# A change to a kernel

A Trainium2 kernel in raw Bass. Each change is traced through the code before it is run; then its result is given, and at the end why.

## The inputs

From the reference program:

~~~python
D_MODEL = 2048
BATCH = 1
SEQ = 256
DEPTH = 1
MIX_WIDTH = D_MODEL
ATTN_WIDTH = MIX_WIDTH // 2
CONV_WIDTH = MIX_WIDTH - ATTN_WIDTH
N_HEADS = 8
HEAD_DIM = ATTN_WIDTH // N_HEADS
QK_DIM = HEAD_DIM // 2
CONV_K = 3
D_FF = ((8 * D_MODEL + 3 * 256 - 1) // (3 * 256)) * 256
N_BUCKETS = 32
MAX_DISTANCE = 128
Q_BLOCK = 128
NORM_EPS = 1e-6
SUBLN_EPS = 1e-5
IN_COLS = 3 * ATTN_WIDTH + 3 * CONV_WIDTH
N_META = 16
HEAD_DIM_2 = 64
RWKV_HEADS = 16
RWKV_WIDTH = RWKV_HEADS * HEAD_DIM_2
FOX_HEADS = 16
FOX_WIDTH = FOX_HEADS * HEAD_DIM_2
DECAY_LORA = 96
AAA_LORA = 96
GATE_LORA = 256
D_FF_2 = -(-8 * D_MODEL // (3 * 256)) * 256
RMS_EPS = 1e-6
GN_EPS = 64e-5
ATTN_SCALE = HEAD_DIM_2 ** -0.5
RWKV_SPLITS = (RWKV_WIDTH, 2 * RWKV_WIDTH, 3 * RWKV_WIDTH,
               3 * RWKV_WIDTH + DECAY_LORA, 3 * RWKV_WIDTH + DECAY_LORA + AAA_LORA)
RWKV_COLS = 3 * RWKV_WIDTH + DECAY_LORA + AAA_LORA + GATE_LORA
FOX_SPLITS = (FOX_WIDTH, 2 * FOX_WIDTH, 3 * FOX_WIDTH)
def setup_inputs(seed=0):
    out = dict(first_inputs(seed))
    for name, value in second_inputs(seed + 1).items():
        if name != "x":
            out[name + "_2"] = value
    return out
def setup_inputs(seed=0):
    import zlib
    import numpy as np
    out = dict(_drawn_inputs(seed))
    spreads = {}
    factors = {'lambda_q1': 3.548,
     'lambda_q2': 56.63,
     'norm1_g_2': 2.999,
     'rwkv_w2_2': 8.0,
     'rwkv_a0_2': 7.363,
     'rwkv_k_k_2': 64.0,
     'rwkv_k_a_2': 5.288,
     'rwkv_gn_w_2': 30.381,
     'rwkv_gn_b_2': 64.0,
     'fox_q_norm_g_2': 8.0,
     'fox_k_norm_g_2': 8.0,
     'norm2_g_2': 8.0}
    for name, (base, spread) in spreads.items():
        noise = np.random.default_rng([zlib.crc32(name.encode()), seed]).standard_normal(out[name].shape)
        drawn = base * np.exp(spread * noise) if base else spread * noise
        out[name] = __import__('jax').numpy.asarray(drawn.astype(out[name].dtype))
    for name, factor in factors.items():
        out[name] = (out[name] * factor).astype(out[name].dtype)
    return out
~~~

## The kernel

This version passes the check below. Parts that the changes do not touch are left out, as marked.

~~~python
import math
from contextlib import ExitStack
import numpy as np
import concourse.bass as bass
from concourse import mybir
P = 128
D = 2048
SEQ = 256
META = 16
TOK = META + SEQ
KT = D // P
FF = 5632
FT = FF // P
HEADS = 8
HD = 128
QK = 64
# ... lines 17 to 19 left out
CT = 1024 // P
LANES = 16
RHD = 64
LORA = 96
RWKV_COLS = 3 * 1024 + 2 * LORA + 256
FOX0 = RWKV_COLS
# ... lines 26 to 31 stand in the diff
MASKED = -1e30
DECAY_SCALE = -math.exp(-0.5)
RMS_EPS = 1e-6
SUBLN_EPS = 1e-5
# ... lines 36 to 40 left out
AX = mybir.AxisListType.X
def constants():
# ... lines 43 to 54 left out
    def sums(n):
# ... lines 56 to 90 left out
class Order:
    def __init__(self, sem, steps):
        self.sem, self.steps, self.next = sem, {s: n + 1 for n, s in enumerate(steps)}, 0
        assert len(self.steps) == len(steps)
    def did(self, step):
        self.next += 1
        assert self.steps[step] == self.next, (step, self.steps[step], self.next)
        return self.sem, 1
    def after(self, step):
        return self.sem, self.steps[step]
class Linear:
# ... lines 102 to 107 stand in the diff
        self.t1 = first_tile + iters * tiles_per_iter
def transformer_pair_kernel(nc, a, out, table_at):
    ctx = ExitStack()
    with ctx:
        sb = lambda name, shape, dt=F32: ctx.enter_context(nc.sbuf_tensor(name, shape, dt))
        sem = lambda name: ctx.enter_context(nc.semaphore(name))
        w_raw = sb("w_raw", [P, RAW, UNIT_K, UNIT_C])
        w_hi = sb("w_hi", [P, 2, UNIT_K, UNIT_C], F32R)
        w_lo = sb("w_lo", [P, 2, UNIT_K, UNIT_C], F32R)
        act_hi = sb("act_hi", [P, KT, TOK], F32R)
        act_lo = sb("act_lo", [P, KT, TOK], F32R)
# ... lines 119 to 121 left out
        T = {n: tab[:, b:e] for n, (b, e) in table_at.items() if e <= n_tab}
        vec = sb("vec", [P, 2, P])
        rstd = sb("rstd", [P, TOK])
        inv = sb("inv", [P, TOK])
        ones = sb("ones", [P, P])
        lam = sb("lam", [P, 8])
        lam_in = sb("lam_in", [P, 4, QK])
        small = sb("small", [P, 64])
        small2 = sb("small2", [RHD, 2, TOK])
# ... lines 131 to 133 left out
        psum = ctx.enter_context(nc.psum_tensor("psum", [P, 8, 512], F32))
# ... lines 135 to 142 left out
        line_dram = nc.dram_tensor("bias_lines", [HEADS, P, SEQ + P], F32, kind="Internal").ap()
        ident = T["ident"]
        G_PRE, G_POST, G_FPRE, G_FPOST, G_CONV, W_CONV, G_SUBLN = 0, 16, 32, 48, 64, 72, 96
        (G_N1, G_N2, V_A0, V_KK, V_KA, V_RK, V_GNW, V_GNB, MU_RKV, MU_W, MU_A, MU_G, G_FQ,
         G_FK) = 0, 16, 32, 40, 48, 56, 64, 72, 80, 104, 105, 106, 108, 109
        def va(col):
            return vec[:, 0, col:col + 1]
        def vb(col):
            return vec[:, 1, col:col + 1]
        X = slice(META, TOK)
        def cols(w, kt0, col, step, width=UNIT_C):
            v = w.rearrange("(k p) n -> p k n", p=P)
            def src(i):
# ... lines 156 to 161 stand in the diff
                return v[:, bass.ds(i, 1), :, col:col + UNIT_C].rearrange("p i k n -> p (i k) n")
            return src
        w_in, w_out, w_down = a["w_in"][0], a["w_out"][0], a["w_down"][0]
        w_in2, w_o2 = a["w_in_2"][0], a["w_o_2"][0]
# ... lines 166 to 174 stand in the diff
            ("down", 11, [rows(w_down, c * UNIT_C) for c in range(4)], 0),
            ("rkv", 6, [cols(w_in2, k, 0, UNIT_C) for k in full], 4),
            ("lora", 1, [cols(w_in2, k, 3072, 0, 448) for k in full], 4),
            ("fox", 6, [cols(w_in2, k, FOX0, UNIT_C) for k in full], 4),
            ("gates", 8, [cols(w_in2, k, GATE0, UNIT_C) for k in full], 4),
            ("branch", 4, [cols(w, k, 0, UNIT_C) for w in (w_a2, w_b2) for k in (0, 4)], 8),
            ("w_o", 4, [cols(w_o2, k, 0, UNIT_C) for k in full], 4),
# ... lines 182 to 194 stand in the diff
        extra_ready = [sem(f"extra_ready{n}") for n in range(RAW)]
        hi_ready = sem("hi_ready")
        lo_ready = sem("lo_ready")
        unit_used = sem("unit_used")
        acc_done = sem("acc_done")
        acc_free = sem("acc_free")
        act_hi_ready = sem("act_hi_ready")
        act_lo_ready = sem("act_lo_ready")
# ... lines 203 to 249 left out
        def unit_mm(lin, i, s, tiles, k0, tok, start, stop, first_of_bank=None):
# ... lines 251 to 253 left out
            for m, (dst, c, wd, place) in enumerate(tiles):
                if start and place is not None and place >= 0:
                    wait(pe, acc_free, lin.t0 + lin.tiles * i + place - 3)
                for k in range(UNIT_K):
                    w1, w0 = w_hi[:, s % 2, k, c:c + wd], w_lo[:, s % 2, k, c:c + wd]
                    x1, x0 = act_hi[:, k0 + k, tok], act_lo[:, k0 + k, tok]
# ... lines 260 to 262 left out
                    mm = pe.matmul(dst, w0, x1, start=False, stop=stop and k == UNIT_K - 1,
                                   skip_group_check=True)
                if m == len(tiles) - 1:
                    mm.then_inc(unit_used, 1)
                elif stop and place != -1:
                    mm.then_inc(acc_done, 1)
        def wait_tile(lin, i, g, m):
            if m == 3:
# ... lines 271 to 277 stand in the diff
                    f()
        def stream_act(lin, hooks={}, after_unit={}):
            def body(i):
                for s in range(len(lin.units)):
# ... lines 282 to 287 left out
        def stream_dve(lin, evac, hooks={}):
# ... lines 289 to 303 left out
        def stream_pe(lin, tok, hooks={}, widths=(P,) * 4, ks=None):
# ... lines 305 to 307 left out
            def body(i):
                for s in range(n):
                    run_hooks(hooks, i, s)
                    g, k = divmod(s, size)
                    c = np.cumsum((0,) + widths)
                    tiles = [(psum[0:widths[m], m, 0:ntok], int(c[m]), widths[m], 4 * g + m)
                             for m in range(4)]
                    if lin.extra:
                        tiles = [(psum[0:96, 4, 0:ntok], UNIT_C - 96, 96, -1)] + tiles
# ... lines 317 to 322 stand in the diff
                body(i, 1)
                body(i + 1, 0)
            body(steps - 2, 1)
            body(steps - 1, 0)
        def down_act(lin, act_base):
            def body(i, slot):
                if isinstance(i, int) and i < 2:
                    nc.scalar.wait_ge(unit_used, lin.u0)
                else:
                    nc.scalar.wait_ge(unit_used, lin.u0 + 4 * (i - 1))
                if isinstance(i, int) and i == 0:
                    nc.scalar.wait_ge(*hid_ready(lin))
                nc.scalar.activation(act_hi[:, 4 * slot:4 * slot + 4, X], hid[:, bass.ds(4 * i, 4), :],
                                     ACT.Copy).then_inc(act_hi_ready, 1)
# ... lines 337 to 370 left out
        def take_tiles(lin, i, g, dst, op1=None):
# ... lines 372 to 377 left out
            def evac(i, g):
                if g == 0:
                    take_tiles(lin, i, 0, lambda m: gate_n[:, m])
                else:
                    take_tiles(lin, i, 1, lambda m: up_n[:, m])
                    nc.vector.wait_ge(silu_done, n + i + 1)
                    nc.vector.wait_ge(acc_free, lin.t0 + 8 * i + 8)
                    nc.vector.tensor_tensor(hid[:, bass.ds(4 * i, 4), :], gate_s, up_n, ALU.mult) \
                        .then_inc(hid_done, 1)
# ... lines 387 to 417 left out
        def norm_inv(name, tok, bank=4):
            n = tok.stop - tok.start
            def f():
                nc.vector.wait_ge(mean_done, NORM[name] + 1)
                nc.vector.tensor_scalar(inv[:, tok], psum[:, bank, 0:n], 1.0 / D, RMS_EPS,
                                        ALU.mult, ALU.add).then_inc(var_done, 1)
                nc.vector.wait_ge(var_done, NORM[name] + 1)
                nc.vector.reciprocal(inv[:, tok], inv[:, tok]).then_inc(inv_done, 1)
            return f
        def norm_rstd(name, tok):
            def f():
                nc.scalar.wait_ge(inv_done, NORM[name] + 1)
                nc.scalar.activation(rstd[:, tok], inv[:, tok], ACT.Sqrt).then_inc(rstd_done, 1)
            return f
        ACT_BASE, at = {}, 0
        for n in ("w_in", "w_out", "ffn", "down", "rkv", "branch", "w_o", "ffn2", "down2"):
            ACT_BASE[n] = at
# ... lines 435 to 440 stand in the diff
            nc.scalar.activation(act_hi[:, k, tok], src, ACT.Copy,
                                 scale=1.0 if gain is None else gain).then_inc(act_hi_ready, 1)
        def part_lo(name, src, k, tok, gain=None):
            nc.vector.wait_ge(act_hi_ready, ACT_BASE[name] + k + 1)
            hi = act_hi[:, k, tok].bitcast(F32)
# ... lines 446 to 452 left out
        def parts_wait(name, units=4, per=4):
# ... lines 454 to 517 left out
        lines_out, bias_loaded = sem("lines_out"), [sem("bias_loaded0"), sem("bias_loaded1")]
# ... lines 519 to 629 left out
        def start_sp_lines():
            nc.sync.wait_ge(*start_dve.after(("line", HEADS - 1)))
            nc.sync.dma_start(line_dram[:, :, 0:SEQ + P - 1].rearrange("h p n -> p h n"), lines) \
                .then_inc(lines_out, 16)
        proj = area(0, 6 * CT, SEQ)
        q_t, k_t, v_t, gb_t, gc_t, hc_t = (proj[:, CT * n:CT * (n + 1)] for n in range(6))
        v_tok = area(12288, 2, 1024)
        bias = area(14336, 2, SEQ)
        s_buf = area(14848, 2, 768)
        e_buf = area(16384, 2, 768)
        wt_buf = area(17920, 2, 384)
        H = HEADS
        at_pe_steps = [("v", n) for n in range(4)]
        at_act_steps = [("v", n) for n in range(4)]
        at_dve_steps = []
        for i in range(H + 1):
            at_pe_steps += [("scores", i)] * (i < H)
            at_pe_steps += [("wt", i - 1), ("o", i - 1)] * (i > 0)
# ... lines 648 to 685 stand in the diff
                            r = slice(c * QK, (c + 1) * QK)
                            n = P * (b + 1)
                            mm = pe.matmul(psum[:, 2 * (i % 2) + c, P * b:P * b + n],
# ... lines 689 to 734 stand in the diff
                    if i >= 2:
                        s.wait_ge(*at_dve.after(("w", i - 2)))
                    for r in range(4):
                        b, c = divmod(r, 2)
                        n = P * (b + 1)
                        col = slice(2 * P * b + c * n, 2 * P * b + (c + 1) * n)
                        mm = s.activation(e_buf[:, i % 2, col], s_buf[:, i % 2, col], ACT.Exp,
# ... lines 742 to 868 stand in the diff
                for s, src in enumerate(lin.units):
                    u = lin.u0 + n * i + s
                    w = src(i)
                    wait(nc.sync, lo_ready, 2 * (u - RAW + 1))
                    nc.sync.dma_start(w_raw[:, s % RAW, :, :], w).then_inc(raw_ready[s % RAW], 16)
# ... lines 874 to 877 left out
        def down_sp(lin):
            def body(i):
                for s, src in enumerate(lin.units):
                    w = src(i)
                    nc.sync.wait_ge(lo_ready, 2 * (lin.u0 + 4 * i + s - RAW + 1))
                    nc.sync.dma_start(w_raw[:, s % RAW, :, :], w).then_inc(raw_ready[s % RAW], 16)
            with nc.sync.Fori(0, lin.iters) as i:
                body(i)
        def down_copy(lin):
            for m in range(KT):
                s, last = m // 4, m | 1
# ... lines 889 to 895 stand in the diff
        BLOCK2_IN = ("rkv", lambda k: vb(G_N1 + k), ALL)
        def take(lin, i, g, dst, tok, widths=(P,) * 4):
            n = tok.stop - tok.start
            for m in range(4):
                wait_tile(lin, i, g, m)
                w = widths[m]
                nc.vector.tensor_tensor(dst(m)[0:w], psum[0:w, m, 0:n], rstd[0:w, tok], ALU.mult) \
                    .then_inc(acc_free, 1)
# ... lines 904 to 1246 left out
                v.tensor_scalar(kf, a_t, 1.0, vb(V_KA + j), ALU.subtract, ALU.mult).then_inc(*D_("t1"))
# ... lines 1248 to 1489 left out
                v.tensor_scalar(fmx, fmx, -1.0, None, ALU.mult).then_inc(*D_("neg"))
# ... lines 1491 to 1609 left out
        def branch_evac(i, g):
# ... lines 1611 to 1613 left out
            for m in range(4):
                wait_tile(lin, i, g, m)
                dst = merged[:, bass.ds(4 * i + m, 1), :] if g == 0 else gated[:, m:m + 1]
                v.tensor_tensor(dst, psum[:, m:m + 1, 0:SEQ], gates[:, bass.ds(KT * g + 4 * i + m, 1), :],
                                ALU.mult).then_inc(acc_free, 1)
            if g == 1:
                v.wait_ge(acc_free, lin.t0 + 8 * i + 8)
                part = merged[:, bass.ds(4 * i, 4), :]
                v.tensor_tensor(part, part, gated, ALU.add).then_inc(merged_done, 1)
        def add_evac(i, g):
            lin, v = L["w_o"], nc.vector
            for m in range(4):
                wait_tile(lin, i, g, m)
                t = res[:, bass.ds(4 * i + m, 1), X]
                v.tensor_tensor(t, psum[:, m:m + 1, 0:SEQ], t, ALU.add).then_inc(acc_free, 1)
        def down2_add():
            lin = L["down2"]
            for m in range(KT):
                s, last = m // 4, m | 1
# ... lines 1633 to 1639 stand in the diff
            return acc_free, L["down2"].t1
        y_out = area(0, 2, D)
        end_pe, end_cp, stored = sem("end_pe"), [sem("end_act"), sem("end_dve")], sem("stored")
        def end_pe_work():
            for n in range(8):
                b, g = divmod(n, 4)
# ... lines 1646 to 1651 left out
        def end_copy(which):
            for n in range(which, 8, 2):
                b, g = divmod(n, 4)
                dst = y_out[:, b, g * 512:(g + 1) * 512]
                if which:
                    nc.vector.wait_ge(end_pe, n + 1)
                    nc.vector.tensor_copy(dst, psum[:, n, :]).then_inc(end_cp[1], 1)
                else:
                    nc.scalar.wait_ge(end_pe, n + 1)
                    nc.scalar.activation(dst, psum[:, n, :], ACT.Copy).then_inc(end_cp[0], 1)
# ... lines 1662 to 1667 left out
        block = ctx.enter_context(nc.Block())
        @block.sync
        def _(sp):
# ... lines 1671 to 1677 stand in the diff
            stream_sp(L["rkv"])
            stream_sp(L["lora"])
            rwkv_sp()
            stream_sp(L["fox"])
# ... lines 1682 to 1686 left out
            end_sp()
        @block.tensor
        def _(pe):
# ... lines 1690 to 1696 stand in the diff
            down_pe(L["down"], ACT_BASE["down"])
            post_pe(1)
            stream_pe(L["rkv"], ALL, both(parts_wait("rkv"), {3: [norm_mean("n1", ALL)]}))
# ... lines 1700 to 1710 left out
        def _(act):
            start_act_work()
            act.wait_ge(*start_dve.after("vec"))
            for k in range(KT):
                if k % 2 == 0:
                    act.wait_ge(*start_dve.after(("x", k)))
# ... lines 1717 to 1723 stand in the diff
                       ffn_silu(L["ffn"], 0))
            down_act(L["down"], ACT_BASE["down"])
            post_act(1, "fpost", L["down"].t1 - KT, *BLOCK2_IN)
# ... lines 1727 to 1732 left out
            act.wait_ge(acc_free, L["gates"].t1)
# ... lines 1734 to 1750 left out
        def _(v):
            start_dve_work()
            for k in range(KT):
                part_lo("w_in", res[:, k, X], k, X, va(G_PRE + k))
            lin = L["w_in"]
            def to_proj(i, g):
                if isinstance(i, int) and i == 0:
                    v.wait_ge(rstd_done, NORM["pre"] + 1)
                    v.wait_ge(lines_out, 16)
# ... lines 1760 to 1766 stand in the diff
            evac = ffn_evac(L["ffn"], 0)
            def ffn_take(i, g):
                if isinstance(i, int) and i == 0 and g == 0:
                    v.wait_ge(rstd_done, NORM["fpre"] + 1)
                evac(i, g)
# ... lines 1772 to 1775 left out
            def to_z(first, widths=(P,) * 4):
                def evac(i, g):
                    if first == 0 and isinstance(i, int) and i == 0:
                        v.wait_ge(rstd_done, NORM["n1"] + 1)
                    take(L["lora" if first else "rkv"], i, g,
                         lambda m: z[:, bass.ds(first + 4 * i + m, 1), 1:ZP], ALL, widths)
# ... lines 1782 to 1836 left out
~~~

## The check

Each version is built for the chip and then run in the instruction-level simulator with its race detector on. The run must end, and the outputs must be finite and agree with the reference within bounds. A version can fail by a data race, a semaphore race, a deadlock, NaN or inf, wrong values, a read of memory that it has not written, or a refusal by the build. The simulator fills memory that was never written with NaN and refuses most reads of bytes that still belong to an earlier tile.

## Change 1, to the kernel above

~~~diff
--- before.py
+++ after.py
@@ -26,6 +26,9 @@
 GATE0 = RWKV_COLS + 3 * 1024 + LANES
 UNIT_K = 4
 UNIT_C = 512
+SIDE_K = 8
+SIDE_C = 256
+SIDE_BANK = 6
 RAW = 4
 LAMBDA_INIT = 0.2
 ARENA = 19400
@@ -102,6 +105,7 @@
     def __init__(self, iters, units, first_unit, first_tile, tiles_per_iter):
         self.iters, self.units = iters, units
         self.u0, self.t0, self.tiles = first_unit, first_tile, tiles_per_iter
+        self.d0, self.whole = 0, True
         self.width = units[0](0).shape[2]
         self.extra = None
         self.u1 = first_unit + iters * len(units)
@@ -156,6 +160,11 @@
                 c = bass.ds(col + step * i, width) if step else slice(col, col + width)
                 return v[:, kt0:kt0 + UNIT_K, c]
             return src
+        def halves(w, blocks):
+            v = w.rearrange("(k p) n -> p k n", p=P)
+            def src(s):
+                return lambda i: v[:, 8 * s:8 * s + 8, blocks[i]:blocks[i] + SIDE_C]
+            return [src(0), src(1)]
         def rows(w, col):
             v = w.rearrange("(i k p) n -> p i k n", p=P, k=UNIT_K)
             def src(i):
@@ -166,9 +175,11 @@
         w_a2, w_b2, w_gu2, w_down2 = (a["w_branch_a_2"][0], a["w_branch_b_2"][0],
                                       a["w_gate_up_2"][0], a["w_down_2"][0])
         full = range(0, KT, UNIT_K)
-        W_OUT_K = (8, 12, 0, 4)
+        W_OUT_K = (0, 4, 8, 12)
+        CONV_BLOCKS = [4096 + SIDE_C * n for n in range(8)] + [3072 + SIDE_C * n for n in range(4)]
         plan = [
-            ("w_in", 12, [cols(w_in, k, 0, UNIT_C) for k in full], 4),
+            ("w_in", 6, [cols(w_in, k, 0, UNIT_C) for k in full], 4),
+            ("conv", 12, halves(w_in, CONV_BLOCKS), 2),
             ("w_out", 4, [cols(w_out, k, 0, UNIT_C) for k in W_OUT_K], 4),
             ("ffn", 11, [cols(a["w_gate"][0], k, 0, UNIT_C) for k in full]
              + [cols(a["w_up"][0], k, 0, UNIT_C) for k in full], 8),
@@ -182,13 +193,15 @@
             ("ffn2", 11, [cols(w_gu2, k, c, UNIT_C) for c in (0, FF) for k in full], 8),
             ("down2", 11, [rows(w_down2, c * UNIT_C) for c in range(4)], 0),
         ]
-        L, u, t = {}, 0, 0
+        L, u, t, d = {}, 0, 0, 0
         for name, iters, units, tiles in plan:
-            L[name] = Linear(iters, units, u, t, tiles)
-            u, t = L[name].u1, L[name].t1
+            lin = L[name] = Linear(iters, units, u, t, tiles)
+            lin.d0, lin.whole = d, tiles != 2
+            u, t = lin.u1, lin.t1
             if tiles == 0:
                 t += KT
-                L[name].t1 = t
+                lin.t1 = t
+            d += (lin.t1 - lin.t0) // 4 * 3 if lin.whole else (lin.t1 - lin.t0) // 2
         L["lora"].extra = [cols(w_in2, k, GATE0 - LANES, 0, 64) for k in full]
         L["lora"].width = UNIT_C
         raw_ready = [sem(f"raw_ready{n}") for n in range(RAW)]
@@ -271,7 +284,7 @@
                 size = len(lin.units) * 4 // max(lin.tiles, 4)
                 nc.vector.wait_ge(unit_used, lin.u0 + len(lin.units) * i + size * (g + 1))
             else:
-                nc.vector.wait_ge(acc_done, lin.t0 // 4 * 3 + lin.tiles // 4 * 3 * i + 3 * g + m + 1)
+                nc.vector.wait_ge(acc_done, lin.d0 + lin.tiles // 4 * 3 * i + 3 * g + m + 1)
         def run_hooks(hooks, i, s):
             if isinstance(i, int) and i == 0:
                 for f in hooks.get(s, ()):
@@ -317,6 +330,81 @@
                     k0 = ks[s] if ks else UNIT_K * k
                     unit_mm(lin, i, s, tiles, k0, tok, k == 0, k == size - 1)
             repeat(nc.tensor, lin.iters, body)
+        def side_view(t, n):
+            return t[:, n].rearrange("p k c -> p (k c)").rearrange("p (k c) -> p k c", c=SIDE_C)
+        def side_sp(lin):
+            for i in range(lin.iters):
+                for s in range(2):
+                    u = lin.u0 + 2 * i + s
+                    nc.sync.wait_ge(lo_ready, 2 * (u - RAW + 1))
+                    nc.sync.dma_start(side_view(w_raw, u % RAW), lin.units[s](i)) \
+                        .then_inc(raw_ready[u % RAW], 16)
+        def side_hi(lin, u, h):
+            if h == 0:
+                nc.scalar.wait_ge(raw_ready[u % RAW], 16 * (u // RAW + 1))
+                nc.scalar.wait_ge(unit_used, u - 1)
+            nc.scalar.activation(w_hi[:, u % 2, 2 * h:2 * h + 2], w_raw[:, u % RAW, 2 * h:2 * h + 2],
+                                 ACT.Copy).then_inc(hi_ready, 1)
+        def side_lo(lin, u, h):
+            nc.vector.wait_ge(hi_ready, 2 * u + h + 1)
+            nc.vector.tensor_tensor(w_lo[:, u % 2, 2 * h:2 * h + 2], w_raw[:, u % RAW, 2 * h:2 * h + 2],
+                                    w_hi[:, u % 2, 2 * h:2 * h + 2].bitcast(F32),
+                                    ALU.subtract).then_inc(lo_ready, 1)
+        def side_mm(lin, u, q, tok):
+            pe, i, (m, part) = nc.tensor, (u - lin.u0) // 2, divmod(q, 2)
+            s = (u - lin.u0) % 2
+            if q == 0:
+                pe.wait_ge(lo_ready, 2 * u + 2)
+            if s == 0 and part == 0:
+                pe.wait_ge(acc_free, lin.t0 + 2 * i + m - 1)
+            hi, lo = side_view(w_hi, u % 2), side_view(w_lo, u % 2)
+            dst = psum[:, SIDE_BANK + m, 0:tok.stop - tok.start]
+            for k in range(4 * part, 4 * part + 4):
+                w1, w0 = hi[:, k, m * P:(m + 1) * P], lo[:, k, m * P:(m + 1) * P]
+                x1, x0 = act_hi[:, SIDE_K * s + k, tok], act_lo[:, SIDE_K * s + k, tok]
+                last = s == 1 and k == SIDE_K - 1
+                pe.matmul(dst, w1, x1, start=s == 0 and k == 0, stop=False, skip_group_check=True)
+                pe.matmul(dst, w1, x0, start=False, stop=False, skip_group_check=True)
+                mm = pe.matmul(dst, w0, x1, start=False, stop=last, skip_group_check=True)
+            if q == 3:
+                mm.then_inc(unit_used, 1)
+            elif s == 1 and q == 1:
+                mm.then_inc(acc_done, 1)
+        def side_pe(lin, tok):
+            for u in range(lin.u0, lin.u1):
+                for q in range(4):
+                    side_mm(lin, u, q, tok)
+                    yield
+        def side_act(lin):
+            side_hi(lin, lin.u0, 0)
+            side_hi(lin, lin.u0, 1)
+            for u in range(lin.u0, lin.u1):
+                for q in range(4):
+                    if q < 2 and u + 1 < lin.u1:
+                        side_hi(lin, u + 1, q)
+                    yield
+        def side_dve(lin, evac):
+            side_lo(lin, lin.u0, 0)
+            side_lo(lin, lin.u0, 1)
+            for u in range(lin.u0, lin.u1):
+                i, s = divmod(u - lin.u0, 2)
+                for q in range(4):
+                    if q == 0 and s == 0 and i > 0:
+                        nc.vector.wait_ge(unit_used, u)
+                        evac(i - 1, 1)
+                    if q in (1, 2) and u + 1 < lin.u1:
+                        side_lo(lin, u + 1, q - 1)
+                    if q == 3 and s == 1:
+                        nc.vector.wait_ge(acc_done, lin.d0 + i + 1)
+                        evac(i, 0)
+                    yield
+            nc.vector.wait_ge(unit_used, lin.u1)
+            evac(lin.iters - 1, 1)
+        def beside(side):
+            def go(n=None):
+                while n != 0 and next(side, "end") != "end":
+                    n = n and n - 1
+            return go
         def down_steps(eng, steps, body):
             body(0, 0)
             with eng.Fori(1, steps - 2, 2) as i:
@@ -435,6 +523,7 @@
             at += L[n].iters if n.startswith("down") else KT
         PREV = {"w_out": "w_in", "ffn": "w_out", "rkv": "down", "branch": "gates", "w_o": "branch",
                 "ffn2": "w_o"}
+        PREV["w_out"] = "conv"
         def part_hi(name, src, k, tok, gain=None):
             if k == 0 and name in PREV:
                 nc.scalar.wait_ge(unit_used, L[PREV[name]].u1)
@@ -648,38 +737,36 @@
             at_act_steps += [("exp", i)] * (i < H)
             at_act_steps += [("wt", i - 1), ("o", i - 1), ("osq", i - 1)] * (i > 0)
             if i < H:
-                at_dve_steps += [(n, i) for n in ("s0", "s", "max0", "max", "neg", "conv1", "conv2",
+                at_dve_steps += [(n, i) for n in ("s0", "s", "max0", "max", "neg",
                                                   "rsum", "rlam", "t0", "t", "w0", "w")]
-        at_pe_steps += ["csum", "osum"] + [("spread", h) for h in range(H)]
-        at_act_steps += ["csq", "crstd", "orstd"]
-        at_dve_steps += ["cvar", "cinv", "ovar", "oinv"] + [("c", j) for j in range(CT)] \
-            + [("a", j) for j in range(CT)]
+        at_pe_steps += ["osum"] + [("spread", h) for h in range(H)] + ["csum"]
+        at_act_steps += ["orstd"] + [("csq", n) for n in range(CT // 2)] + ["crstd"]
+        at_dve_steps += ["ovar", "oinv"] + [("a", j) for j in range(CT)] \
+            + [(f"conv{t}", j) for j in range(CT) for t in (1, 2)] + ["cvar", "cinv"] \
+            + [("c", j) for j in range(CT)]
         at_pe = Order(sem("attn_pe"), at_pe_steps)
         at_act = Order(sem("attn_act"), at_act_steps)
         at_dve = Order(sem("attn_dve"), at_dve_steps)
-        at_pool = Order(sem("attn_pool"), ["z", "y", "c"])
+        at_pool = Order(sem("attn_pool"), ["z", "y"] + [("c", n) for n in range(CT // 2)])
         mx, sums, rs = small[:, 0:8], small[:, 8:16], small[:, 16:24]
-        rows_sm = inv[0:H, 0:SEQ]
-        def mixer_sp():
-            nc.sync.wait_ge(lines_out, 16)
-            for h in range(H):
-                if h >= 2:
-                    nc.sync.wait_ge(*at_dve.after(("s", h - 2)))
-                line = line_dram[h]
-                src = bass.AP(tensor=line.tensor, offset=line.offset + P - 1,
-                              ap=[[SEQ + P - 1, P], [1, SEQ]])
-                nc.sync.dma_start(bias[:, h % 2], src).then_inc(bias_loaded[h % 2], 16)
-        def mixer_pe():
+        rows_sm = small2[0:H, 0, 0:SEQ]
+        CONV_DST = [gc_t, hc_t, gb_t]
+        def mixer_pe(side):
             pe = nc.tensor
+            pe.wait_ge(*start_dve.after(("line", H - 1)))
+            side(2)
             pe.wait_ge(acc_free, L["w_in"].t1)
             for n in range(4):
                 for j in range(4):
                     b, h = divmod(4 * n + j, H)
-                    mm = pe.transpose(psum[:, 4 + n, j * P:(j + 1) * P], v_t[:, h, b * P:(b + 1) * P], ident)
+                    mm = pe.transpose(psum[:, n, j * P:(j + 1) * P], v_t[:, h, b * P:(b + 1) * P], ident)
                 mm.then_inc(*at_pe.did(("v", n)))
+            side(1)
             for i in range(H + 1):
                 if i < H:
-                    if i >= 2:
+                    if i < 2:
+                        pe.wait_ge(*at_act.after(("v", 2 * i + 1)))
+                    else:
                         pe.wait_ge(*at_dve.after(("s", i - 2)))
                     for b in range(2):
                         for c in range(2):
@@ -689,46 +776,55 @@
                                            q_t[r, i, b * P:(b + 1) * P], k_t[r, i, 0:n],
                                            start=True, stop=True)
                     mm.then_inc(*at_pe.did(("scores", i)))
+                    side(3)
                 if i > 0:
                     h = i - 1
                     pe.wait_ge(*at_dve.after(("w", h)))
-                    if h == 0:
-                        pe.wait_ge(*at_act.after(("v", 3)))
-                    if h >= 2:
-                        pe.wait_ge(*at_act.after(("osq", h - 2)))
                     w = s_buf[:, h % 2]
-                    wt = psum[:, 4 + h % 2]
+                    wt = psum[:, 4]
                     pe.transpose(wt[:, 0:P], w[:, 0:P], ident)
                     pe.transpose(wt[:, P:2 * P], w[:, P:2 * P], ident)
                     pe.transpose(wt[:, 2 * P:3 * P], w[:, 2 * P:3 * P], ident) \
                         .then_inc(*at_pe.did(("wt", h)))
+                    side(3)
                     pe.wait_ge(*at_act.after(("wt", h)))
-                    o, ws = psum[:, 6 + h % 2], wt_buf[:, h % 2]
+                    if h >= 1:
+                        pe.wait_ge(*at_act.after(("osq", h - 1)))
+                    o, ws = psum[:, 5], wt_buf[:, h % 2]
                     hc = slice(h * P, (h + 1) * P)
                     pe.matmul(o[:, 0:SEQ], v_tok[:, 0, hc], ws[:, 0:SEQ], start=True, stop=False,
                               skip_group_check=True)
                     pe.matmul(o[:, P:SEQ], v_tok[:, 1, hc], ws[:, SEQ:SEQ + P], start=False,
                               stop=True, skip_group_check=True).then_inc(*at_pe.did(("o", h)))
-            pe.wait_ge(*at_act.after("csq"))
-            for j in range(CT):
-                mm = pe.matmul(psum[:, 0, 0:SEQ], ones[:, :], gc_t[:, j], start=j == 0, stop=j == CT - 1)
-            mm.then_inc(*at_pe.did("csum"))
+                    side(3)
+            pe.wait_ge(*at_act.after(("osq", H - 1)))
             for h in range(H):
                 mm = pe.matmul(psum[0:H, 1, 0:SEQ], T["tile_to_row"][:, 7 - h:15 - h], k_t[:, h],
                                start=h == 0, stop=h == H - 1)
             mm.then_inc(*at_pe.did("osum"))
+            side(4)
             pe.wait_ge(*at_act.after("orstd"))
             for h in range(H):
                 if h >= 4:
                     pe.wait_ge(*at_dve.after(("a", h - 4)))
                 pe.matmul(psum[:, 2 + h % 4, 0:SEQ], ident[0:H, h:h + 1].broadcast_to([H, P]),
                           rows_sm, start=True, stop=True).then_inc(*at_pe.did(("spread", h)))
-        def mixer_act():
+                if h == 3:
+                    side(2)
+            side()
+            for j in range(CT):
+                if j % 2 == 0:
+                    pe.wait_ge(*at_act.after(("csq", j // 2)))
+                mm = pe.matmul(psum[:, 0, 0:SEQ], ones[:, :], gc_t[:, j], start=j == 0, stop=j == CT - 1)
+            mm.then_inc(*at_pe.did("csum"))
+        def mixer_act(side):
             s = nc.scalar
+            side(2)
             for n in range(4):
                 s.wait_ge(*at_pe.after(("v", n)))
-                s.activation(v_tok[:, n // 2, (n % 2) * 512:(n % 2 + 1) * 512], psum[:, 4 + n, :],
+                s.activation(v_tok[:, n // 2, (n % 2) * 512:(n % 2 + 1) * 512], psum[:, n, :],
                              ACT.Copy).then_inc(*at_act.did(("v", n)))
+            side(1)
             for i in range(H + 1):
                 if i < H:
                     s.wait_ge(*at_dve.after(("neg", i)))
@@ -742,127 +838,160 @@
                                           bias=mx[:, 4 * (i % 2) + r:4 * (i % 2) + r + 1],
                                           accum_out=sums[:, 4 * (i % 2) + r:4 * (i % 2) + r + 1])
                     mm.then_inc(*at_act.did(("exp", i)))
+                    side(3)
                 if i > 0:
                     h = i - 1
                     s.wait_ge(*at_pe.after(("wt", h)))
-                    s.activation(wt_buf[:, h % 2], psum[:, 4 + h % 2, 0:384], ACT.Copy) \
+                    s.activation(wt_buf[:, h % 2], psum[:, 4, 0:384], ACT.Copy) \
                         .then_inc(*at_act.did(("wt", h)))
+                    side(3)
                     s.wait_ge(*at_pe.after(("o", h)))
-                    s.activation(q_t[:, h], psum[:, 6 + h % 2, 0:SEQ], ACT.Copy) \
+                    s.activation(q_t[:, h], psum[:, 5, 0:SEQ], ACT.Copy) \
                         .then_inc(*at_act.did(("o", h)))
-                    s.activation(k_t[:, h], psum[:, 6 + h % 2, 0:SEQ], ACT.Square) \
+                    s.activation(k_t[:, h], psum[:, 5, 0:SEQ], ACT.Square) \
                         .then_inc(*at_act.did(("osq", h)))
-            s.wait_ge(*at_pool.after("c"))
-            s.activation(gc_t, gb_t, ACT.Square).then_inc(*at_act.did("csq"))
+                    side(3)
+            side(4)
+            s.wait_ge(*at_dve.after("oinv"))
+            s.activation(rows_sm, rows_sm, ACT.Sqrt).then_inc(*at_act.did("orstd"))
+            side()
+            for j in range(CT):
+                s.wait_ge(*at_dve.after(("a", j)))
+                if j == 0:
+                    s.wait_ge(unit_used, L["conv"].u1 - 1)
+                s.activation(act_hi[:, j, X], v_t[:, j], ACT.Copy).then_inc(act_hi_ready, 1)
+            for n in range(CT // 2):
+                s.wait_ge(*at_pool.after(("c", n)))
+                s.wait_ge(*at_dve.after(("conv2", 2 * n + 1)))
+                s.activation(gc_t[:, 2 * n:2 * n + 2], gb_t[:, 2 * n:2 * n + 2], ACT.Square) \
+                    .then_inc(*at_act.did(("csq", n)))
             s.wait_ge(*at_dve.after("cinv"))
             s.activation(rstd[:, X], inv[:, X], ACT.Sqrt).then_inc(*at_act.did("crstd"))
-            s.wait_ge(*at_dve.after("oinv"))
-            s.activation(rows_sm, rows_sm, ACT.Sqrt).then_inc(*at_act.did("orstd"))
-            for n, (o, j) in enumerate([("c", j) for j in range(CT)] + [("a", j) for j in range(CT)]):
-                s.wait_ge(*at_dve.after((o, j)))
-                if o == "c":
-                    part_hi("w_out", hc_t[:, j], CT + j, X) if n else part_hi0("w_out", hc_t[:, j], CT + j)
-                else:
-                    part_hi("w_out", v_t[:, j], j, X)
-        def part_hi0(name, src, k):
-            nc.scalar.wait_ge(unit_used, L[PREV[name]].u1)
-            nc.scalar.activation(act_hi[:, k, X], src, ACT.Copy).then_inc(act_hi_ready, 1)
-        def mixer_dve():
+            s.wait_ge(unit_used, L["conv"].u1)
+            for j in range(CT):
+                s.wait_ge(*at_dve.after(("c", j)))
+                s.activation(act_hi[:, CT + j, X], hc_t[:, j], ACT.Copy).then_inc(act_hi_ready, 1)
+        def mixer_dve(side):
             v = nc.vector
-            for i in range(H):
-                v.wait_ge(*at_pe.after(("scores", i)))
-                v.wait_ge(bias_loaded[i % 2], 16 * (i // 2 + 1))
-                if i >= 2:
-                    v.wait_ge(*at_pe.after(("wt", i - 2)))
-                q = 4 * (i % 2)
-                sb_, eb = s_buf[:, i % 2], e_buf[:, i % 2]
-                s0 = sb_[:, 0:256].rearrange("p (c k) -> p c k", c=2)
-                s1 = sb_[:, 256:768].rearrange("p (c k) -> p c k", c=2)
-                pair = psum[:, 2 * (i % 2):2 * (i % 2) + 2]
-                p0 = pair[:, :, 0:P]
-                p1 = pair[:, :, P:P + SEQ]
-                b1 = bias[:, i % 2].unsqueeze(1)
-                v.scalar_tensor_tensor(out=s0, in0=p0, scalar=QK ** -0.5,
-                                       in1=b1[:, :, P:SEQ].broadcast_to([P, 2, P]),
-                                       op0=ALU.mult, op1=ALU.add).then_inc(*at_dve.did(("s0", i)))
-                v.scalar_tensor_tensor(out=s1, in0=p1, scalar=QK ** -0.5,
-                                       in1=b1.broadcast_to([P, 2, SEQ]),
-                                       op0=ALU.mult, op1=ALU.add).then_inc(*at_dve.did(("s", i)))
-                v.wait_ge(*at_dve.after(("s0", i)))
-                v.tensor_reduce(mx[:, q:q + 2], s0, AX, ALU.max).then_inc(*at_dve.did(("max0", i)))
-                v.wait_ge(*at_dve.after(("s", i)))
-                v.tensor_reduce(mx[:, q + 2:q + 4], s1, AX, ALU.max) \
-                    .then_inc(*at_dve.did(("max", i)))
-                v.wait_ge(*at_dve.after(("max", i)))
-                v.tensor_scalar(mx[:, q:q + 4], mx[:, q:q + 4], -1.0, None, ALU.mult) \
-                    .then_inc(*at_dve.did(("neg", i)))
-                if i == 0:
-                    v.wait_ge(*at_pool.after("y"))
+            side(3)
+            for i in range(H + 1):
+                if i < H:
+                    v.wait_ge(*at_pe.after(("scores", i)))
+                    v.wait_ge(bias_loaded[i % 2], 16 * (i // 2 + 1))
+                    if i >= 2:
+                        v.wait_ge(*at_pe.after(("wt", i - 2)))
+                    q = 4 * (i % 2)
+                    sb_, eb = s_buf[:, i % 2], e_buf[:, i % 2]
+                    s0 = sb_[:, 0:256].rearrange("p (c k) -> p c k", c=2)
+                    s1 = sb_[:, 256:768].rearrange("p (c k) -> p c k", c=2)
+                    pair = psum[:, 2 * (i % 2):2 * (i % 2) + 2]
+                    p0 = pair[:, :, 0:P]
+                    p1 = pair[:, :, P:P + SEQ]
+                    b1 = bias[:, i % 2].unsqueeze(1)
+                    v.scalar_tensor_tensor(out=s0, in0=p0, scalar=QK ** -0.5,
+                                           in1=b1[:, :, P:SEQ].broadcast_to([P, 2, P]),
+                                           op0=ALU.mult, op1=ALU.add).then_inc(*at_dve.did(("s0", i)))
+                    v.scalar_tensor_tensor(out=s1, in0=p1, scalar=QK ** -0.5,
+                                           in1=b1.broadcast_to([P, 2, SEQ]),
+                                           op0=ALU.mult, op1=ALU.add).then_inc(*at_dve.did(("s", i)))
+                    v.wait_ge(*at_dve.after(("s0", i)))
+                    v.tensor_reduce(mx[:, q:q + 2], s0, AX, ALU.max).then_inc(*at_dve.did(("max0", i)))
+                    v.wait_ge(*at_dve.after(("s", i)))
+                    v.tensor_reduce(mx[:, q + 2:q + 4], s1, AX, ALU.max) \
+                        .then_inc(*at_dve.did(("max", i)))
+                    v.wait_ge(*at_dve.after(("max", i)))
+                    v.tensor_scalar(mx[:, q:q + 4], mx[:, q:q + 4], -1.0, None, ALU.mult) \
+                        .then_inc(*at_dve.did(("neg", i)))
+                    side(3)
+                    v.wait_ge(*at_act.after(("exp", i)))
+                    v.reciprocal(rs[:, q:q + 4], sums[:, q:q + 4]).then_inc(*at_dve.did(("rsum", i)))
+                    v.wait_ge(*at_dve.after(("rsum", i)))
+                    v.tensor_scalar(rs[:, q + 1:q + 4:2], rs[:, q + 1:q + 4:2], lam[:, 4:5], None,
+                                    ALU.mult).then_inc(*at_dve.did(("rlam", i)))
+                    v.wait_ge(*at_dve.after(("rlam", i)))
+                    v.tensor_scalar(eb[:, P:2 * P], eb[:, P:2 * P], rs[:, q + 1:q + 2], None, ALU.mult) \
+                        .then_inc(*at_dve.did(("t0", i)))
+                    v.tensor_scalar(eb[:, 512:768], eb[:, 512:768], rs[:, q + 3:q + 4], None, ALU.mult) \
+                        .then_inc(*at_dve.did(("t", i)))
+                    v.wait_ge(*at_dve.after(("t0", i)))
+                    v.scalar_tensor_tensor(out=sb_[:, 0:P], in0=eb[:, 0:P], scalar=rs[:, q:q + 1],
+                                           in1=eb[:, P:2 * P], op0=ALU.mult, op1=ALU.subtract) \
+                        .then_inc(*at_dve.did(("w0", i)))
+                    v.wait_ge(*at_dve.after(("t", i)))
+                    v.scalar_tensor_tensor(out=sb_[:, P:3 * P], in0=eb[:, 256:512],
+                                           scalar=rs[:, q + 2:q + 3],
+                                           in1=eb[:, 512:768], op0=ALU.mult, op1=ALU.subtract) \
+                        .then_inc(*at_dve.did(("w", i)))
+                    side(3 if i == 0 else 6)
+            side(6)
+            v.wait_ge(*at_pe.after("osum"))
+            v.tensor_scalar(rows_sm, psum[0:H, 1, 0:SEQ], 1.0 / HD, SUBLN_EPS, ALU.mult, ALU.add) \
+                .then_inc(*at_dve.did("ovar"))
+            v.wait_ge(*at_dve.after("ovar"))
+            v.reciprocal(rows_sm, rows_sm).then_inc(*at_dve.did("oinv"))
+            side(2)
+            for j in range(CT):
+                v.wait_ge(*at_pe.after(("spread", j)))
+                v.scalar_tensor_tensor(out=v_t[:, j], in0=q_t[:, j], scalar=lam[:, 5:6],
+                                       in1=psum[:, 2 + j % 4, 0:SEQ], op0=ALU.mult,
+                                       op1=ALU.mult).then_inc(*at_dve.did(("a", j)))
+            side(2)
+            v.wait_ge(*at_pool.after("y"))
+            for j in range(CT):
                 for tap in (1, 2):
                     if tap == 2:
-                        v.wait_ge(*at_dve.after(("conv1", i)))
-                    v.scalar_tensor_tensor(out=gc_t[:, i, tap:SEQ], in0=hc_t[:, i, 0:SEQ - tap],
-                                           scalar=va(W_CONV + CT * (2 - tap) + i),
-                                           in1=gc_t[:, i, tap:SEQ], op0=ALU.mult, op1=ALU.add) \
-                        .then_inc(*at_dve.did((f"conv{tap}", i)))
-                v.wait_ge(*at_act.after(("exp", i)))
-                v.reciprocal(rs[:, q:q + 4], sums[:, q:q + 4]).then_inc(*at_dve.did(("rsum", i)))
-                v.wait_ge(*at_dve.after(("rsum", i)))
-                v.tensor_scalar(rs[:, q + 1:q + 4:2], rs[:, q + 1:q + 4:2], lam[:, 4:5], None,
-                                ALU.mult).then_inc(*at_dve.did(("rlam", i)))
-                v.wait_ge(*at_dve.after(("rlam", i)))
-                v.tensor_scalar(eb[:, P:2 * P], eb[:, P:2 * P], rs[:, q + 1:q + 2], None, ALU.mult) \
-                    .then_inc(*at_dve.did(("t0", i)))
-                v.tensor_scalar(eb[:, 512:768], eb[:, 512:768], rs[:, q + 3:q + 4], None, ALU.mult) \
-                    .then_inc(*at_dve.did(("t", i)))
-                v.wait_ge(*at_dve.after(("t0", i)))
-                v.scalar_tensor_tensor(out=sb_[:, 0:P], in0=eb[:, 0:P], scalar=rs[:, q:q + 1],
-                                       in1=eb[:, P:2 * P], op0=ALU.mult, op1=ALU.subtract) \
-                    .then_inc(*at_dve.did(("w0", i)))
-                v.wait_ge(*at_dve.after(("t", i)))
-                v.scalar_tensor_tensor(out=sb_[:, P:3 * P], in0=eb[:, 256:512],
-                                       scalar=rs[:, q + 2:q + 3],
-                                       in1=eb[:, 512:768], op0=ALU.mult, op1=ALU.subtract) \
-                    .then_inc(*at_dve.did(("w", i)))
+                        v.wait_ge(*at_dve.after(("conv1", j)))
+                    v.scalar_tensor_tensor(out=gc_t[:, j, tap:SEQ], in0=hc_t[:, j, 0:SEQ - tap],
+                                           scalar=va(W_CONV + CT * (2 - tap) + j),
+                                           in1=gc_t[:, j, tap:SEQ], op0=ALU.mult, op1=ALU.add) \
+                        .then_inc(*at_dve.did((f"conv{tap}", j)))
+                if j % 2:
+                    side(1)
+            side()
+            for j in range(CT):
+                part_lo_n("w_out", v_t[:, j], j, j)
             v.wait_ge(*at_pe.after("csum"))
             v.tensor_scalar(inv[:, X], psum[:, 0, 0:SEQ], 1.0 / 1024, RMS_EPS, ALU.mult, ALU.add) \
                 .then_inc(*at_dve.did("cvar"))
             v.wait_ge(*at_dve.after("cvar"))
             v.reciprocal(inv[:, X], inv[:, X]).then_inc(*at_dve.did("cinv"))
-            v.wait_ge(*at_pe.after("osum"))
             v.wait_ge(*at_act.after("crstd"))
-            v.tensor_scalar(rows_sm, psum[0:H, 1, 0:SEQ], 1.0 / HD, SUBLN_EPS, ALU.mult, ALU.add) \
-                .then_inc(*at_dve.did("ovar"))
-            v.wait_ge(*at_dve.after("ovar"))
-            v.reciprocal(rows_sm, rows_sm).then_inc(*at_dve.did("oinv"))
             for j in range(CT + 3):
                 if j < CT:
                     v.scalar_tensor_tensor(out=hc_t[:, j], in0=gb_t[:, j], scalar=va(G_CONV + j),
                                            in1=rstd[:, X], op0=ALU.mult, op1=ALU.mult) \
                         .then_inc(*at_dve.did(("c", j)))
                 if j >= 3:
-                    part_lo_n("w_out", hc_t[:, j - 3], CT + j - 3, j - 3)
-            for j in range(CT + 3):
-                if j < CT:
-                    v.wait_ge(*at_pe.after(("spread", j)))
-                    v.scalar_tensor_tensor(out=v_t[:, j], in0=q_t[:, j], scalar=lam[:, 5:6],
-                                           in1=psum[:, 2 + j % 4, 0:SEQ], op0=ALU.mult,
-                                           op1=ALU.mult).then_inc(*at_dve.did(("a", j)))
-                if j >= 3:
-                    part_lo_n("w_out", v_t[:, j - 3], j - 3, CT + j - 3)
+                    part_lo_n("w_out", hc_t[:, j - 3], CT + j - 3, CT + j - 3)
+        def conv_evac(i, m):
+            dst = CONV_DST[i // 4][:, 2 * (i % 4) + m]
+            nc.vector.tensor_tensor(dst, psum[:, SIDE_BANK + m, 0:SEQ], rstd[:, X], ALU.mult) \
+                .then_inc(acc_free, 1)
         def part_lo_n(name, src, k, nth):
             nc.vector.wait_ge(act_hi_ready, ACT_BASE[name] + nth + 1)
             nc.vector.tensor_tensor(act_lo[:, k, X], src, act_hi[:, k, X].bitcast(F32),
                                     ALU.subtract).then_inc(act_lo_ready, 1)
         def mixer_pool():
             g = nc.gpsimd
-            g.wait_ge(acc_free, L["w_in"].t1)
+            g.wait_ge(lines_out, 16)
+            for h in range(H):
+                if h >= 2:
+                    g.wait_ge(*at_dve.after(("s", h - 2)))
+                line = line_dram[h]
+                src = bass.AP(tensor=line.tensor, offset=line.offset + P - 1,
+                              ap=[[SEQ + P - 1, P], [1, SEQ]])
+                g.dma_start(bias[:, h % 2], src).then_inc(bias_loaded[h % 2], 16)
+            g.wait_ge(acc_free, L["conv"].t0 + 16)
             g.tensor_tensor(hc_t, gc_t, hc_t, ALU.mult).then_inc(*at_pool.did("z"))
             g.wait_ge(*at_pool.after("z"))
             w2 = vec[:, 0, W_CONV + 2 * CT:W_CONV + 3 * CT].unsqueeze(2).broadcast_to([P, CT, SEQ])
             g.tensor_tensor(gc_t, hc_t, w2, ALU.mult).then_inc(*at_pool.did("y"))
-            g.wait_ge(*at_dve.after(("conv2", H - 1)))
-            g.tensor_tensor(gb_t, gc_t, gb_t, ALU.mult).then_inc(*at_pool.did("c"))
+            for n in range(CT // 2):
+                c = slice(2 * n, 2 * n + 2)
+                g.wait_ge(*at_dve.after(("conv2", 2 * n + 1)))
+                g.wait_ge(acc_free, L["conv"].t0 + 16 + 2 * n + 2)
+                g.tensor_tensor(gb_t[:, c], gc_t[:, c], gb_t[:, c], ALU.mult) \
+                    .then_inc(*at_pool.did(("c", n)))
         def stream_sp_first(lin, between):
             n = len(lin.units)
             def body(i):
@@ -889,7 +1018,7 @@
                 if last % 4 == 3:
                     nc.vector.wait_ge(unit_used, lin.u1 - 3 + s)
                 else:
-                    nc.vector.wait_ge(acc_done, lin.t0 // 4 * 3 + 3 * s + last % 4 + 1)
+                    nc.vector.wait_ge(acc_done, lin.d0 + 3 * s + last % 4 + 1)
                 nc.vector.tensor_copy(f_out[:, m], down_out(m)).then_inc(acc_free, 1)
         ALL = slice(0, TOK)
         PIECES = [slice(0, META), slice(META, META + P), slice(META + P, TOK)]
@@ -1633,7 +1762,7 @@
                 if last % 4 == 3:
                     nc.vector.wait_ge(unit_used, lin.u1 - 3 + s)
                 else:
-                    nc.vector.wait_ge(acc_done, lin.t0 // 4 * 3 + 3 * s + last % 4 + 1)
+                    nc.vector.wait_ge(acc_done, lin.d0 + 3 * s + last % 4 + 1)
                 nc.vector.tensor_tensor(res[:, m, X], down_out(m), res[:, m, X], ALU.add) \
                     .then_inc(acc_free, 1)
         def final_ready(k):
@@ -1671,7 +1800,7 @@
             start_sp()
             start_sp_late()
             stream_sp_first(L["w_in"], start_sp_lines)
-            mixer_sp()
+            side_sp(L["conv"])
             stream_sp(L["w_out"])
             stream_sp(L["ffn"])
             down_sp(L["down"])
@@ -1690,7 +1819,7 @@
             start_pe_work()
             stream_pe(L["w_in"], X, both(parts_wait("w_in"),
                                          {1: [start_lines_pe], 3: [norm_mean("pre", X)]}))
-            mixer_pe()
+            mixer_pe(beside(side_pe(L["conv"], X)))
             stream_pe(L["w_out"], X, parts_wait("w_out"), ks=W_OUT_K)
             post_pe(0)
             stream_pe(L["ffn"], X, both(parts_wait("ffn"), {3: [norm_mean("fpre", X)]}))
@@ -1717,7 +1846,7 @@
                 part_hi("w_in", res[:, k, X], k, X, va(G_PRE + k))
             stream_act(L["w_in"], {1: [norm_square("pre", X)],
                                    4: [start_act_lambda, norm_rstd("pre", X)]})
-            mixer_act()
+            mixer_act(beside(side_act(L["conv"])))
             stream_act(L["w_out"])
             post_act(0, "post", L["w_out"].t0, "ffn", lambda k: va(G_FPRE + k), X)
             stream_act(L["ffn"], {1: [norm_square("fpre", X)], 4: [norm_rstd("fpre", X)]},
@@ -1760,7 +1889,7 @@
                 take_tiles(lin, i, g, lambda m: proj[:, bass.ds(4 * i + m, 1), :])
             stream_dve(lin, to_proj, {2: [norm_sum("pre", X)], 3: [start_dve_lines],
                                       4: [norm_inv("pre", X)]})
-            mixer_dve()
+            mixer_dve(beside(side_dve(L["conv"], conv_evac)))
             stream_dve(L["w_out"], lambda i, g: copy_tiles(
                 L["w_out"], i, g, lambda m: f_out[:, bass.ds(4 * i + m, 1), :]))
             post_dve(0, "post", lambda k: va(G_POST + k), "ffn", lambda k: va(G_FPRE + k), X)
~~~

### Trace

1. Hunks in order.
 - Constants SIDE_K=8, SIDE_C=256, SIDE_BANK=6.
 - `Linear` gains `d0` and `whole`.
 - `halves` gives weight sources of shape [128, 8, 256].
 - Plan: `w_in` drops to 6 iterations, `conv` is added (12 iterations, 2 units, 2 tiles), and W_OUT_K is reordered.
 - `acc_done` thresholds now use `lin.d0`.
 - `side_*` generators: w_raw, w_hi, w_lo, PSUM banks 6 and 7, and raw_ready, hi_ready, lo_ready, unit_used, acc_free, acc_done.
 - `PREV["w_out"]`, the step lists and `rows_sm` (now in small2) change.
 - `mixer_pe`, `mixer_act` and `mixer_dve` call `side(n)`; wt and o use the single banks 4 and 5.
 - The bias DMA moves to Pool, and the Pool product is split in four.
 - `side_sp` replaces `mixer_sp`, and the calls pass `beside(...)`.

2. Totals. w_in has 24 units and 24 tiles, so conv has u0=24, u1=48, t0=24, t1=48. w_out still begins at unit 48 and tile 48. d0 is 18 for conv (6·3) and 18+12=30 for w_out. `side_mm` increments acc_done once per iteration (s=1, q=1), which is 12 times. The counts agree.

3. Shapes and columns. `side_view` turns [128, 4, 512] into [128, 8, 256] with the same 2048 elements, and DMA and matmul use the same view. Blocks 0–3 are columns 4096 on (gc), 4–7 are 5120 on (hc), and 8–11 are 3072 on (gb). `CONV_DST = [gc_t, hc_t, gb_t]` matches. Slot u%4 starts at 24%4=0 and the raw_ready threshold is 16·(u//4+1), which is consistent.

4. PSUM. Does a side group disturb another? Bank 6 holds m=0 and bank 7 holds m=1, each started once, at s=0, k=0. The Trainium skill's PSUM page says that `first_mm` clears a whole bank × quadrant, and each group has its own bank. Bank reuse waits for `lin.t0 + 2 * i + m - 1`, which is tile m of iteration i-1. This closes.

5. act_hi reuse. ACT writes k=0..7 for w_out after unit_used ≥ 47, when units up to 46 are done; unit 47 has s=1 and reads k=8..15. The second half waits for 48. This closes.

6. Bank 0 for w_out: can the first matmul overtake the DVE read of csum, now that attention parts come first? Unit 48 needs its lo part. `stream_dve(L["w_out"], ...)` makes it after `mixer_dve`, in which DVE waits for its own `cvar`. The exact PE wait is in left-out lines 251–253, so this rests partly on unseen code.

7. Progress of the generators. `beside` runs exactly n yields per call. Let c be the number of yields an engine has executed, so call c performs unit offset r=(c-1)//4, quarter q=(c-1)%4.
 - ACT, q<2: `side_hi(lin, u + 1, q)`. The hi halves of offset r+1 are issued at c=4r+1 and c=4r+2. The first also waits for unit_used, meaning PE c ≥ 4r.
 - DVE, q in (1,2): `side_lo(lin, u + 1, q - 1)`, at c=4r+2 and 4r+3. Each needs ACT to have executed c-1.
 - PE at q=0 of offset r>0 needs DVE c ≥ 4r-1, and at the start of iteration i>0 it needs DVE c ≥ 8i for evac(i-1, 0).
 - DVE also needs PE c=8i at its c=8i+1, and PE c=8i+6 at its c=8i+8.

8. Positions, from the printed `side(n)` calls.
 - ACT: `side(2)` → 2, after v → 3, exp0 → 6, exp1 → 9, wt0 → 12, o0/osq0 → 15. Then i=2 begins with `s.wait_ge(*at_dve.after(("neg", i)))`.
 - PE: 2, after v 3, scores0 → 6, scores1 → 9, wt0 → 12, o0 → 15, scores2 → 18, then it waits for w1.
 - DVE: `side(3)` → 3, neg0 → 6, w0 → 9 (3 because i == 0), neg1 → 12, w1 → 18 (6 because i=1). Only then does i=2 begin, with s0, s, max and neg2.

9. First trips. DVE c=3 needs ACT c=2, issued before ACT waits for v. After neg0, DVE c=6 needs ACT c=5, which follows exp0, and exp0 needs only neg0. ACT c=5 needs PE c=4, which follows scores0. DVE c=7 needs ACT c=6. DVE c=8 needs PE c=6, and c=9 needs PE c=8, which follows scores1. PE c=9 needs DVE c=8. The i=0 trip passes.

10. Trip i=1. DVE issues neg1, then c=10 needs ACT c=9, which follows exp1. DVE c=11 needs ACT c=10, which follows wt0; PE produces wt0 after w0. DVE reaches 12 and issues the instructions up to w1.

11. The `side(6)` after w1. DVE c=13 does nothing (c-1=12 is q=0 of offset 3, s=1). c=14 needs ACT c=13 and c=15 needs ACT c=14. ACT runs to 15 after o0, so both pass. c=16 needs acc_done from PE c=14, which passes. c=17 needs PE c=16; scores2 waits only for s of head 0, so this passes too.

12. DVE c=18: index 17 is offset 4, q=1, so it calls `side_lo(lin, 29, 0)`. Its line is `nc.vector.wait_ge(hi_ready, 2 * u + h + 1)`, a wait for 59. Who supplies that? It is `side_hi(lin, 29, 0)`, at offset 4, q=0, which is ACT c=17. ACT stands at 15 and gets 16 to 18 only from the `side(3)` after exp2. exp2 waits for neg2. DVE issues neg2 only after this `side(6)` returns. ACT waits for DVE, and DVE waits for ACT.

13. Can anything else raise hi_ready? During the mixer only `side_hi` increments it, and in ACT's queue order. The stream_act body is left out, but the printed lo_ready threshold in the SP streams counts two per unit, and the side code assumes two hi increments per unit as well. Could PE release either side? PE can reach 18, take w1 and issue wt1, but ACT takes wt1 only after exp2. PE raises neither neg nor hi_ready. The suspicion follows through to a standstill.

14. Is the i=0 trip safe for the same reason that i=1 fails? At its end DVE stops at c=9; 8 and 9 are q=3 and q=0, which call no `side_lo`. At i=1 the end is c=18, which is q=1. DVE is one quarter too far ahead there, and timing cannot change that.

15. Remaining places. `rows_sm` in small2 has 8 partitions and 256 of 272 columns, and ovar writes it before oinv and orstd use it. The bias DMA on Pool now starts straight after lines_out; earlier users of arena 14336 on are in left-out lines, so that stays open. The Pool operands are all SBUF. rstd is rewritten by crstd only after the conv evacuations, because cinv comes after DVE's final `side()`.

16. Weighing: the circular wait in step 12 occurs on every schedule in the second head of the mixer, before the attention outputs exist. The bias area is only an open point. The forecast is a deadlock between DVE at hi_ready ≥ 59 and ACT at neg of head 2.

Verdict before the run: it deadlocks (chance of passing: 4 in 100).

### Result

The version deadlocked.

~~~text
DeadlockException: Deadlock detected!
simulate(): machine quiescent with 30 timeline(s) still parked — deadlock:
  core 0 I-11827: parked on SemWait { wait: SyncWait { sync_type: semaphore, id: 141, ant_name: Some("attn_dve"), wait_mode: sem_ge_imm, wait_value: Some(27), wait_reg: None }, receive_overhead_ns: 4 }
  core 0 I-13561: parked on SemWait { wait: SyncWait { sync_type: semaphore, id: 108, ant_name: Some("hi_ready"), wait_mode: sem_ge_imm, wait_value: Some(59), wait_reg: None }, receive_overhead_ns: 7 }
  core 0 I-157: parked on SemWait { wait: SyncWait { sync_type: semaphore, id: 109, ant_name: Some("lo_ready"), wait_mode: sem_ge_imm, wait_value: Some(60), wait_reg: None }, receive_overhead_ns: 0 }
  core 0 I-1629: parked on SemWait { wait: SyncWait { sync_type: semaphore, id: 109, ant_name: Some("lo_ready"), wait_mode: sem_ge_imm, wait_value: Some(60), wait_reg: None }, receive_overhead_ns: 29 }
[cut]
~~~

## Trying a fix

Step 12 found this fault. `hi_ready` 59 is DVE's wait in `side_lo(lin, 29, 0)`; `attn_dve` 27 is ACT's wait for neg of head 2 (11·2+5). The message is cut. DVE must arrive two quarters earlier at each head, and regain them before the spreads.

~~~diff
--- before.py
+++ after.py
@@ -874,5 +874,5 @@
         def mixer_dve(side):
             v = nc.vector
-            side(3)
+            side(1)
             for i in range(H + 1):
                 if i < H:
@@ -924,5 +924,5 @@
                         .then_inc(*at_dve.did(("w", i)))
                     side(3 if i == 0 else 6)
-            side(6)
+            side(8)
             v.wait_ge(*at_pe.after("osum"))
             v.tensor_scalar(rows_sm, psum[0:H, 1, 0:SEQ], 1.0 / HD, SUBLN_EPS, ALU.mult, ALU.add) \
~~~

After w of head i ≥ 1 DVE stands at 9i+7 instead of 9i+9, so its last `side_lo` needs at most ACT 9i+6, reached before exp of head i+1. PE's waits also resolve. `side(8)` keeps 78 before osum and 80 before the spreads, where PE's quarter 80 needs DVE 80; without it a second deadlock follows. The open risk is a race or wrong values in the tail, which the first run never reached. Chance of passing: 82 in 100.

The patched version passed the check.

The pass bears out the cure; a chip was not tried. At the end of a head from 1 to 6, DVE's lead over ACT falls from three quarters to one, so DVE no longer waits there for an ACT quarter behind the next head's exp; the change's overlap stays, with two quarters moved from before the first head to before osum. "at each head" is too wide: by the counts heads 1, 2, 3, 5 and 6 block. "before the spreads" is too narrow: after a3 would do. In the count of step 7 it is PE's quarter 81, the first of iteration 10, that needs DVE 80; quarter 80 has no wait. The `side(2)` after oinv could take them instead. No run tested `side(8)` alone.

## Why change 1 failed

A `side(n)` call on an in-order engine may wait only for partner quarters that the partner reaches without main work that depends on what follows the call. The rule comes from the code, together with the Trainium skill's PSUM page, where ScalarE and VectorE queues are strict FIFO. Before the change `mixer_dve` held no weight work, so its head loop had no such wait. A chip would hang as well (not run).

The trace in hindsight. The forecast was right. Step 12 decided it, on the counts of steps 7 to 11. Step 13 stops PE's account at wt1; by the same counts PE goes on to quarter 20 and parks at the next. Step 14's one quarter holds for head 1; head 2 needs two, which the patched version gives.

Step 6 rested partly on left-out lines. Step 13's count of two hi_ready increments per earlier unit was inferred, and the message agrees with it. The bias area of step 15 stayed open. The patched version keeps that placement and passes in the simulator, which settles nothing for a chip.

To carry over. When side work is dealt out by hand-counted `side(n)` calls on several in-order engines, tabulate each engine's running count at every wait of the main work, and check that no quarter needs a partner's quarter that lies behind a main step depending on what the waiting engine issues only after that quarter.
